# A change to a kernel

A Trainium2 kernel in Tile for eight cores. Each change is traced through the code before it is run; then its result is given, and at the end why.

## The inputs

From the reference program:

~~~python
D_MODEL = 2048
BATCH = 1
SEQ = 256
DEPTH = 1
DIFF_HEADS = 8
DIFF_HEAD_DIM = 64
DIFF_V_DIM = 2 * DIFF_HEAD_DIM
DIFF_WIDTH = DIFF_HEADS * DIFF_V_DIM
SWA_Q_HEADS = 16
SWA_KV_HEADS = 4
SWA_GROUP = SWA_Q_HEADS // SWA_KV_HEADS
SWA_HEAD_DIM = 64
SWA_WIDTH = SWA_Q_HEADS * SWA_HEAD_DIM
SWA_KV_WIDTH = SWA_KV_HEADS * SWA_HEAD_DIM
WINDOW = 128
Q_BLOCK = 128
D_FF = 5504
NORM_EPS = 1e-6
N_BRANCHES = 2
NEG_INF = -1e30
COL_SIZES = (DIFF_WIDTH, DIFF_WIDTH, DIFF_WIDTH, SWA_WIDTH, SWA_KV_WIDTH, SWA_KV_WIDTH, N_BRANCHES * D_MODEL)
IN_COLS = DIFF_WIDTH * 3 + SWA_WIDTH + 2 * SWA_KV_WIDTH + N_BRANCHES * D_MODEL
kernel_name = "hybrid_diffattn_swa_sink_gated_macaron"
_drawn_inputs = setup_float32
def setup_float32(seed: int = 0) -> dict:
    key = jax.random.key(0)
    ks = jax.random.split(key, 20)
    f32 = jnp.float32
    def w(k, shape, fan_in):
        return jax.random.normal(k, shape, f32) * (fan_in ** -0.5)
    def gain(k, dim):
        return 1.0 + 0.02 * jax.random.normal(k, (DEPTH, dim), f32)
    return {
        "x": jax.random.normal(ks[0], (BATCH, SEQ, D_MODEL), f32),
        "ffn1_norm_pre": gain(ks[1], D_MODEL),
        "ffn1_w_in": w(ks[2], (DEPTH, D_MODEL, 2 * D_FF), D_MODEL),
        "ffn1_w_out": w(ks[3], (DEPTH, D_FF, D_MODEL), D_FF),
        "ffn1_norm_post": gain(ks[4], D_MODEL),
        "mix_norm_pre": gain(ks[5], D_MODEL),
        "w_in": w(ks[6], (DEPTH, D_MODEL, IN_COLS), D_MODEL),
        "diff_lambda": 0.1 * jax.random.normal(ks[7], (DEPTH, 4, DIFF_HEAD_DIM), f32),
        "diff_subln": gain(ks[8], DIFF_V_DIM),
        "swa_sinks": 0.5 * jax.random.normal(ks[9], (DEPTH, SWA_Q_HEADS), f32),
        "w_branch_diff": w(ks[10], (DEPTH, DIFF_WIDTH, D_MODEL), DIFF_WIDTH),
        "w_branch_swa": w(ks[11], (DEPTH, SWA_WIDTH, D_MODEL), SWA_WIDTH),
        "w_out": w(ks[12], (DEPTH, D_MODEL, D_MODEL), D_MODEL),
        "mix_norm_post": gain(ks[13], D_MODEL),
        "ffn2_norm_pre": gain(ks[14], D_MODEL),
        "ffn2_w_in": w(ks[15], (DEPTH, D_MODEL, 2 * D_FF), D_MODEL),
        "ffn2_w_out": w(ks[16], (DEPTH, D_FF, D_MODEL), D_FF),
        "ffn2_norm_post": gain(ks[17], D_MODEL),
    }
def setup_float32(seed=0):
    import zlib
    import numpy as np
    out = dict(_drawn_inputs(seed))
    spreads = {}
    factors = {'ffn1_norm_pre': 3.036,
     'ffn1_norm_post': 4.606,
     'diff_subln': 11.218,
     'swa_sinks': 17.708,
     'mix_norm_post': 10.917,
     'ffn2_norm_pre': 18.579,
     'ffn2_norm_post': 117.278}
    for name, (base, spread) in spreads.items():
        noise = np.random.default_rng([zlib.crc32(name.encode()), seed]).standard_normal(out[name].shape)
        drawn = base * np.exp(spread * noise) if base else spread * noise
        out[name] = __import__('jax').numpy.asarray(drawn.astype(out[name].dtype))
    for name, factor in factors.items():
        out[name] = (out[name] * factor).astype(out[name].dtype)
    return out
def setup_inputs():
    return {k: jnp.asarray(v).astype(jnp.bfloat16) for k, v in setup_float32(0).items()}
~~~

## The kernel

This version passes the check below. Parts that the changes do not touch are left out, as marked.

~~~python
import math
import numpy as np
import concourse.bass as bass
from concourse import mybir
BF = mybir.dt.bfloat16
F32 = mybir.dt.float32
ACT = mybir.ActivationFunctionType
OP = mybir.AluOpType
AX = mybir.AxisListType
ET = mybir.EngineType
P = 128
NKT = 16
def pos(k):
    return (k % 2) * 8 + k // 2
DFF = 688
NJ = 6
EPS = 1e-6
ALL8 = ("core_a", "core_b", "hbm")
def input_shard_spec():
    return {
        "ffn1_w_out": (None, ALL8, None),
        "ffn2_w_out": (None, ALL8, None),
        "w_branch_diff": (None, None, ALL8),
        "w_branch_swa": (None, None, ALL8),
        "w_out": (None, ALL8, None),
        "swa_sinks": (None, ALL8),
    }
# ... lines 28 to 53 left out
def _own_sel():
    import ml_dtypes
    c = np.zeros((8, P, 16), np.float32)
    for r in range(8):
        for t in range(16):
            c[r, 16 * r + t, t] = 1.0
    return c.reshape(8 * P, 16).astype(ml_dtypes.bfloat16)
def kernel(tc, ins, outs):
    nc = tc.nc
    pid = nc.partition_id()
# ... lines 64 to 74 left out
    ):
        def pa(dtype=F32):
            return ps.tile([P, 512 if dtype == F32 else 1024], dtype, tag="a", bufs=6, name="pa")
        def po(dtype=F32):
            return ps.tile([P, 512 if dtype == F32 else 1024], dtype, tag="o", bufs=2, name="po")
        loads = []
        def ld(out, in_, depth=None):
            d = nc.sync.dma_start(out=out, in_=in_)
            if depth is not None and len(loads) >= depth:
                tc.add_manual_dep(d.ins, loads[-depth].ins.name,
                                  mybir.DependencyInfo(mybir.DependencyClass.Sync, mybir.DependencyReason.DATA),
                                  reason="bounded load queue")
            loads.append(d)
        cbf = per.tile([P, 1296], BF, name="cbf")
        graw = per.tile([80, 128], BF, name="graw")
        xr = [per.tile([P, 2048], BF, name=f"xr{h}") for h in range(2)]
        W1 = [per.tile([P, 2, 640], BF, name=f"w1_{k}") for k in range(NKT)]
        WR = per.tile([P, NKT, 2, 64], BF, name="wr")
        W2 = [per.tile([P, 2048], BF, name=f"w2_{j}") for j in range(NJ)]
        bias = per.tile([P, 3, 256], F32, name="bias")
        own = per.tile([P, 16], BF, name="own")
        subln = per.tile([P, 128], BF, name="subln")
        lamr = per.tile([P, 256], BF, name="lamr")
        snk = per.tile([P, 2], BF, name="snk")
        WM = [per.tile([P, 4, 1152], BF, name=f"wm{g}") for g in range(4)]
        WO = per.tile([P, 2, 2048], BF, name="wo")
        gains = per.tile([P, 96], F32, name="gains")
        gperm = per.tile([P, 96], F32, name="gperm")
        gpp = per.tile([P, 2, 16], F32, name="gpp")
        gfin = per.tile([P, 256], BF, name="gfin")
        XT = [per.tile([P, NKT, P], BF, name=f"xt{h}") for h in range(2)]
        RB = [per.tile([P, P], F32, name=f"rb{h}") for h in range(2)]
        RR0 = [per.tile([P, 1], F32, name=f"rr{h}") for h in range(2)]
        XRES = [per.tile([P, NKT, 16], F32, name=f"xres{h}") for h in range(2)]
        identf = per.tile([P, P], F32, name="identf")
        onesf = per.tile([P, P], F32, name="onesf")
        modf = per.tile([P, P], F32, name="modf")
        cst = per.tile([P, 4], F32, name="cst")
        KT = per.tile([P, 2, 2, P], BF, name="kt_all")
        QZ = [per.tile([P, 4, P], BF, name=f"qz{h}") for h in range(2)]
        VV = per.tile([P, 2, 192], BF, name="vv")
        GT = [per.tile([P, 4, P], F32, name=f"gt{h}") for h in range(2)]
        RCV = [per.tile([P, 2048], BF, name=f"rcv{h}") for h in range(2)]
        HB = [per.tile([P, 2048], BF, name=f"hb{h}") for h in range(2)]
        OBT = [per.tile([P, 2048], BF, name=f"ob{h}") for h in range(2)]
        RBX = [[per.tile([P, P], F32, name=f"rbx{s}{h}") for h in range(2)] for s in range(2)]
        OB = [t[:].rearrange("p (r f) -> p r f", r=8) for t in OBT]
        FB = HB
        YP = xr
        WB = [XT[i][:].rearrange("p k t -> p (k t)").rearrange("p (r c) -> p r c", r=8) for i in range(2)]
        ident, ones, sel = cbf[:, 0:128], cbf[:, 128:256], cbf[:, 256:272]
        selc = cbf[:, 272:1296].rearrange("p (c m) -> p c m", c=8)
        wz = per.tile([P, 512], BF, name="wz")
        nc.vector.memset(wz[:], 0.0)
        def warm(n):
            o = po()
            for _ in range(n):
                nc.tensor.matmul(o[:], wz[:, 0:P], wz[:], start=True, stop=True)
        nc.scalar.dma_start(out=graw[0:16, :], in_=ins["ffn1_norm_pre"][0, :].rearrange("(k d) -> k d", k=16))
        ld(cbf[:, 0:272], cbf_d[:, 0:272])
        for q in range(2):
            ld(xr[0][:, q * 1024:(q + 1) * 1024], x[0, 0:128, q * 1024:(q + 1) * 1024])
        for i, n in enumerate(["ffn1_norm_post", "mix_norm_pre", "mix_norm_post", "ffn2_norm_pre"]):
            nc.scalar.dma_start(out=graw[16 * i + 16:16 * i + 32, :], in_=ins[n][0, :].rearrange("(k d) -> k d", k=16))
        nc.scalar.preload_act_table_set("natural_log_exp_and_others")
        nc.gpsimd.memset(WR[:, :, :, 48:64], 0.0)
        for h in range(2):
            nc.gpsimd.memset(QZ[h][:].rearrange("p a t -> p (a t)"), 0.0)
        def load_w1(name, depth, mid=None):
            src = ins[name][0].rearrange("k (g c) -> k g c", g=2)
            rs = ins[name][0].rearrange("(k p) (g c) -> p k g c", p=P, g=2)
            for k in range(NKT):
                if depth is None:
                    ld(W1[k][:], src[k * P:(k + 1) * P, :, bass.ds(pid * DFF, 640)])
                else:
                    for g in range(2):
                        ld(W1[k][:, g, :], src[k * P:(k + 1) * P, g, bass.ds(pid * DFF, 640)], depth)
                if mid and k in mid:
                    mid[k]()
                if k in (10, 12):
                    g = (k - 10) // 2
                    ld(WR[:, :, g, 0:48], rs[:, :, g, bass.ds(pid * DFF + 640, 48)], depth)
        def load_w2(name, depth):
            w = 1024 if depth is None else 512
            for q in range(2048 // w):
                for j in range(NJ):
                    n = min(P, DFF - j * P)
                    cs = slice(q * w, q * w + w)
                    ld(W2[j][:n, cs], ins[name][0, j * P:j * P + n, cs], depth)
        def load_x1():
            ld(xr[1][:], x[0, 128:256, :])
            ld(own[:], own_d[bass.ds(pid * P, P), :])
        load_w1("ffn1_w_in", None, {1: load_x1})
        load_w2("ffn1_w_out", None)
        ld(lamr[:], ins["diff_lambda"].rearrange("o a d -> o (a d)").broadcast_to([P, 256]))
        ld(snk[:], ins["swa_sinks"][0:1, :].broadcast_to([P, 2]))
        ld(subln[:], ins["diff_subln"][0:1, :].broadcast_to([P, 128]))
        wi = ins["w_in"][0]
        half = pid // 2
        D, DG, DB = 4, 3, 4
        def load_qkv():
            for g in range(4):
                rows = wi[g * 512:(g + 1) * 512, :].rearrange("(k p) c -> p k c", p=P)
                for k in range(4):
                    ld(WM[g][:, k, 0:512].rearrange("p (s c) -> p s c", s=4),
                       rows[:, k, 0:4096].rearrange("p (s c) -> p s c", s=4)[:, :, bass.ds(pid * 128, 128)], D)
                for s in range(2):
                    ld(WM[g][:, :, 512 + 64 * s:576 + 64 * s], rows[:, :, bass.ds(half * 64 + (4096 + 256 * s), 64)], D)
        def load_gates():
            for g in range(4):
                rows = wi[g * 512:(g + 1) * 512, :].rearrange("(k p) c -> p k c", p=P)
                for s in range(2):
                    ld(WM[g][:, :, 640 + 256 * s:896 + 256 * s],
                       rows[:, :, bass.ds(pid * 256 + (4608 + 2048 * s), 256)], DG)
        def load_small():
            ld(bias[:].rearrange("p a b -> p (a b)"), bias_d[bass.ds(pid * P, P), :], D)
        def load_branch():
            for i, n in enumerate(["w_branch_diff", "w_branch_swa"]):
                for q in range(4):
                    ld(WB[i][:, 2 * q:2 * q + 2, :], ins[n][0, 256 * q:256 * q + 256, :].rearrange("(k p) c -> p k c", p=P), DB)
            for q in range(4):
                for j in range(2):
                    ld(WO[:, j, q * 512:(q + 1) * 512], ins["w_out"][0, j * P:(j + 1) * P, q * 512:(q + 1) * 512], DB)
        def load_late_small():
            ld(cbf[:, 272:1296], cbf_d[:, 272:1296], D)
            for c in range(8):
                ld(gfin[16 * c:16 * c + 16, :], ins["ffn2_norm_post"][0:1, 256 * c:256 * c + 256].broadcast_to([16, 256]), D)
# ... lines 202 to 204 left out
        GN = {n: i for i, n in enumerate(["pre1", "post1", "prem", "postm", "pre2"])}
        G1 = gains[:, 0:16]
        def gq(n):
            return gperm[:, 16 * GN[n]:16 * GN[n] + 16]
        for i, v in enumerate([EPS, math.log(0.5), math.log(0.8)]):
            nc.vector.memset(cst[:, i:i + 1], v)
        LB = {1.0: 0.0, 0.5: cst[:, 1:2], 0.8: cst[:, 2:3]}
        def rpow(dst, src, n, post):
            nc.scalar.activation(dst, src, ACT.Ln, bias=cst[:, 0:1], scale=1.0 / n)
            nc.scalar.activation(dst, dst, ACT.Exp, bias=LB[post], scale=-0.5)
        def sigm(dst, src):
            nc.vector.tensor_scalar(src, src, -43.0, None, OP.max)
            nc.scalar.activation(dst, src, ACT.Exp, scale=-1.0)
            nc.scalar.activation(dst, dst, ACT.Ln, bias=1.0)
            nc.scalar.activation(dst, dst, ACT.Exp, scale=-1.0)
# ... lines 220 to 223 left out
        def gains_rest():
            gp = po(BF)
            nc.tensor.transpose(gp[:, 0:80], graw[:], ident[0:80, 0:80])
            nc.vector.tensor_copy(gains[:, 16:80], gp[:, 16:80])
            nc.vector.tensor_copy(gperm[:, 0:80].rearrange("p (n j c) -> p n j c", n=5, j=2), gains[:, 0:80].rearrange("p (n c j) -> p n j c", n=5, j=2))
            nc.vector.tensor_tensor(gpp[:, 0, :], gq("post1"), gq("prem"), OP.mult)
            nc.vector.tensor_tensor(gpp[:, 1, :], gq("postm"), gq("pre2"), OP.mult)
# ... lines 231 to 241 left out
        def stage0_ss(h):
            ss = wk.tile([P, 1], F32, name="ss0")
            nc.scalar.activation(WO[:, h, :], xr[h][:], ACT.Square, accum_out=ss[:])
            rpow(RR0[h][:], ss[:], 2048, 1.0)
            return ss
        def stage0_s(h):
            dg = wk.tile([P, P], F32, bufs=1, name="dg")
            nc.vector.tensor_scalar(dg[:], identf[:], RR0[h][:], None, OP.mult)
            rp = po()
            nc.tensor.matmul(rp[:, 0:128], onesf[:], dg[:], start=True, stop=True)
            nc.scalar.copy(RB[h][:], rp[:, 0:128])
            op_ = po()
            for k in range(NKT):
                nc.tensor.matmul(op_[:, pos(k) * 16:(pos(k) + 1) * 16], xr[h][:, k * P:(k + 1) * P], own[:], start=True, stop=True)
            nc.scalar.copy(XRES[h][:].rearrange("p k t -> p (k t)"), op_[:, 0:256])
        class FfnIn:
            def __init__(self, xsrc):
                self.x = xsrc
                self.b = [pa() for _ in range(3)]
            def k(self, k):
                for t in range(10):
                    nc.tensor.matmul(
                        self.b[t // 4][:, (t % 4) * P:(t % 4 + 1) * P], W1[k][:, t % 2, (t // 2) * P:(t // 2 + 1) * P], self.x(k),
                        start=(k == 0 and t % 4 == 0), stop=(k == NKT - 1), skip_group_check=True)
            def rem(self):
                for k in range(NKT):
                    nc.tensor.matmul(self.b[2][:, 2 * P:3 * P], WR[:, k].rearrange("p g c -> p (g c)"), self.x(k),
                                     start=False, stop=(k == NKT - 1), skip_group_check=True)
            def silu(self, rb):
                hT = wk.tile([P, NJ, P], BF, tag="hT", name="hT")
                parts = []
                for b in range(2):
                    v = self.b[b][:].rearrange("p (j g t) -> p j g t", j=2, g=2)
                    parts.append((v[:, :, 0, :], v[:, :, 1, :], hT[:, 2 * b:2 * b + 2, :], P, 2))
                v = self.b[2][:].rearrange("p (j t) -> p j t", j=4)
                parts.append((v[:, 0:1, :], v[:, 1:2, :], hT[:, 4:5, :], P, 1))
                parts.append((v[0:48, 2:3, :], v[64:112, 2:3, :], hT[0:48, 5:6, :], 48, 1))
                self.hT = hT
                def fin(i, g1, th):
                    gg, uu, hh, n, c = parts[i]
                    nc.vector.tensor_tensor(th[:n], th[:n], g1[:n], OP.mult)
                    nc.vector.tensor_tensor(hh, uu, th[:n], OP.mult)
                prev = None
                for i, (gg, uu, hh, n, c) in enumerate(parts):
                    g1 = wk.tile([P, c, P], F32, tag=f"g1{i}", bufs=1, name="g1")
                    th = wk.tile([P, c, P], F32, tag=f"th{i}", bufs=1, name="th")
                    nc.vector.tensor_tensor(g1[:n], gg, rb[:n, :].unsqueeze(1).broadcast_to([n, c, P]), OP.mult)
                    sigm(th[:n], g1[:n])
                    if prev:
                        fin(*prev)
                    prev = (i, g1, th)
                    yield
                fin(*prev)
                yield
        with tc.collective(replica_groups=G8, shared_outs=[t[:] for t in [*RCV, *HB, *OBT, *RBX[0], *RBX[1]]], sems=26) as cc:
            sems = list(cc.sems)
            def send(dst, src, **kw):
                s = sems.pop(0)
                inc = cc.remote_dma_broadcast_einops(dst, src, remote_sem=s, **kw)
                cc.wait_inc(s, inc, acquire=[dst])
            def project(h, lhs, rhs, nk, rr, alloc):
                yp = YP[h]
                sc = rr if rr is not None else 1.0
                for c in range(8):
                    cs = slice(c * 256, c * 256 + 256)
                    o = alloc()
                    for j in range(nk):
                        nc.tensor.matmul(o[:, 0:256], lhs(j), rhs(j)[:, cs], start=(j == 0), stop=(j == nk - 1))
                        if j < nk - 1:
                            yield
                    if c % 2 == 0:
                        nc.vector.tensor_scalar(yp[:, cs], o[:, 0:256], sc, None, OP.mult)
                    else:
                        nc.scalar.mul(yp[:, cs], o[:, 0:256], sc)
                    if c in (3, 7):
                        hs = slice((c - 3) * 256, (c + 1) * 256)
                        send(RCV[h][:, hs], yp[:, hs], rearrange="R (S p) f -> S (R p) f")
                    yield
            def ffn_out(h, hT, rr):
                def kk(j):
                    return min(P, DFF - j * P)
                return project(h, lambda j: hT[:kk(j), j, :], lambda j: W2[j][:kk(j), :], NJ, rr, pa)
            def colsum(src):
                sq = wk.tile([P, 256], BF, tag="sq", name="sq")
                nc.scalar.activation(sq[:], src, ACT.Square)
                return sq
            def colsum_mm(sq):
                sp = pa()
                for k in range(NKT):
                    nc.tensor.matmul(sp[:, 0:16], ones, sq[:, k * 16:(k + 1) * 16], start=(k == 0), stop=(k == NKT - 1))
                return sp
            def b16(v):
                return v.unsqueeze(1).broadcast_to([P, NKT, 16])
            def bk(v):
                return v.unsqueeze(2).broadcast_to([P, NKT, 16])
            RRX = {}
            def chain(s, h, post, pre, scale):
                rcv = RCV[h]
                xgp = wk.tile([P, NKT, 16], F32, tag="xgp", name="xgp")
                nc.gpsimd.tensor_tensor(xgp[:], XRES[h][:], bk(gq(pre)), OP.mult)
                yield
                yt = pa()
                for k in range(NKT):
                    nc.tensor.matmul(yt[:, pos(k) * 16:(pos(k) + 1) * 16], rcv[:, k * P:(k + 1) * P], sel, start=True, stop=True)
                y3 = yt[:, 0:256].rearrange("p (k t) -> p k t", k=NKT)
                sq = colsum(yt[:, 0:256])
                yg = wk.tile([P, NKT, 16], F32, tag="yg", bufs=1, name="yg")
                nc.vector.tensor_tensor(yg[:], y3, bk(gpp[:, s, :]), OP.mult)
                yx = wk.tile([P, NKT, 16], F32, tag="yx", bufs=1, name="yx")
                nc.vector.tensor_tensor(yx[:], y3, bk(gq(post)), OP.mult)
                yield
                sp = colsum_mm(sq)
                r = wk.tile([P, 16], F32, tag="r", name="r")
                rpow(r[:], sp[:, 0:16], 2048, scale)
                nc.vector.tensor_tensor(yg[:], yg[:], b16(r[:]), OP.mult)
                hn = wk.tile([P, NKT, 16], BF, tag="hn", name="hn")
                nc.vector.tensor_tensor(hn[:], yg[:], xgp[:], OP.add)
                send(HB[h][:].rearrange("p (r f) -> p r f", r=8), hn[:].rearrange("p k t -> p (k t)"), repeat="R p f -> S p R f")
                nc.vector.tensor_tensor(yx[:], yx[:], b16(r[:]), OP.mult)
                nc.vector.tensor_tensor(XRES[h][:], yx[:], XRES[h][:], OP.add)
                sq2 = colsum(XRES[h][:].rearrange("p k t -> p (k t)"))
                yield
                sp2 = colsum_mm(sq2)
                r2 = wk.tile([P, 16], F32, tag="r2", name="r2")
                rpow(r2[:], sp2[:, 0:16], 2048, 1.0)
                send(RBX[s][h][:].rearrange("p (r f) -> p r f", r=8), r2[:], repeat="R p f -> S p R f")
                yield
                rp = pa()
                nc.tensor.matmul(rp[:, 0:1], RBX[s][h][0:1, :], onesf[0:1, 0:1], start=True, stop=True)
                rr = wk.tile([P, 2], F32, tag=f"rrx{s}", name="rr")
                nc.scalar.copy(rr[:, 0:1], rp[:, 0:1])
                nc.scalar.mul(rr[:, 1:2], rp[:, 0:1], 0.125)
                RRX[s, h] = rr
                yield
            def final_res(h):
                xt = pa()
                for j in range(2):
                    nc.tensor.transpose(xt[:, j * P:(j + 1) * P], XRES[h][:, j * 8:(j + 1) * 8, :].rearrange("p k t -> p (k t)"), identf[:])
                xf = wk.tile([P, NKT, 16], F32, tag="xgp", name="xf")
                nc.scalar.copy(xf[:].rearrange("p k t -> p (k t)"), xt[:, 0:256])
                return xf
            def final_norm(h, xf):
                rcv = RCV[h]
                yt = pa()
                for c in range(8):
                    nc.tensor.matmul(yt[:, 0:256], selc[:, c, :], rcv[:, c * 256:(c + 1) * 256], start=(c == 0), stop=(c == 7))
                jq = wk.tile([P, 256], BF, tag="sq", name="jq")
                sf = wk.tile([P, 1], F32, tag="sf", name="sf")
                nc.scalar.activation(jq[:], yt[:, 0:256], ACT.Square, accum_out=sf[:])
                yg = wk.tile([P, 256], F32, tag="yg", bufs=1, name="ygf")
                nc.vector.tensor_tensor(yg[:], yt[:, 0:256], gfin[:], OP.mult)
                yield
                sp = pa()
                nc.tensor.matmul(sp[:, 0:1], modf[:], sf[:], start=True, stop=True)
                r = wk.tile([P, 1], F32, tag="rf", name="rf")
                rpow(r[:], sp[:, 0:1], 2048, 0.5)
                xff = xf[:].rearrange("p k t -> p (k t)")
                fb3 = FB[h][:].rearrange("p (q c f) -> p q c f", q=2, c=8)
                od3 = out[0, h * P:(h + 1) * P, :].rearrange("t (c q f) -> t q c f", c=8, q=2)
                for q in range(2):
                    fs = slice(q * 128, q * 128 + 128)
                    xo = wk.tile([P, 128], BF, tag=f"xo{q}", name="xo")
                    nc.vector.scalar_tensor_tensor(xo[:], yg[:, fs], r[:], xff[:, fs], OP.mult, OP.add)
                    send(FB[h][:, q * 1024:(q + 1) * 1024], xo[:], repeat="R (c t) f -> S (R t) (c f)", sizes={"c": 8})
                    nc.sync.dma_start(out=od3[:, q], in_=fb3[:, q])
                yield
            def hsrc(h):
                return lambda k: HB[h][:].rearrange("p (r f) -> p r f", r=8)[:, :, pos(k) * 16:(pos(k) + 1) * 16]
            def wm(k):
                return WM[k // 4][:, k % 4, :]
            def mix_unit(o, col, h):
                hs = hsrc(h)
                for k in range(NKT):
                    nc.tensor.matmul(o, wm(k)[:, col:col + P], hs(k), start=(k == 0), stop=(k == NKT - 1))
                    if k == 7:
                        yield
            QV = {}
            def qkv(h):
                for br, (ck, cq) in enumerate(((128, 0), (512, 384))):
                    qk = pa()
                    QV[h, br] = qk
                    yield from mix_unit(qk[:, 0:P], ck, h)
                    yield
                    yield from mix_unit(qk[:, P:2 * P], cq, h)
                    nc.scalar.copy(QZ[h][0:64, 2 * br, :], qk[0:64, P:2 * P])
                    nc.scalar.copy(QZ[h][64:128, 2 * br + 1, :], qk[64:128, P:2 * P])
                    if br == 1:
                        vt = wk.tile([P, 2, P], BF, tag="vt", name="vt")
                        QV[h, 3] = vt
                        nc.scalar.copy(vt[64:128, 1, :], qk[64:128, 0:P])
                    yield
                v = pa()
                yield from mix_unit(v[:, 0:P], 256, h)
                nc.scalar.copy(vt[:, 0, :], v[:, 0:128])
                yield
            def k_evac(h, br):
                qk = QV[h, br]
                rb = RBX[0][h]
                if br == 0:
                    nc.vector.tensor_tensor(KT[:, 0, h, :], qk[:, 0:P], rb[:], OP.mult)
                else:
                    nc.vector.tensor_tensor(KT[0:64, 1, h, :], qk[0:64, 0:P], rb[0:64, :], OP.mult)
                    nc.vector.tensor_tensor(KT[64:128, 1, h, :], qk[0:64, 0:P], rb[0:64, :], OP.mult)
            def v_tr(h):
                vt = QV[h, 3]
                vp = pa(BF)
                nc.tensor.transpose(vp[:, 0:P], vt[:, 0, :], ident)
                nc.tensor.transpose(vp[:, P:P + 64], vt[64:128, 1, :], ident[64:128, 64:128])
                nc.scalar.mul(VV[:, h, :], vp[:, 0:192], RRX[0, h][:, 0:1])
            GP = {}
            def gates(h):
                for q in range(2):
                    g = pa()
                    GP[h, q] = g
                    for i in range(2):
                        yield from mix_unit(g[:, i * P:(i + 1) * P], 640 + (2 * q + i) * P, h)
                        yield
            def g_evac(h, q):
                rbb = RBX[0][h][:].unsqueeze(1).broadcast_to([P, 2, P])
                gt = GT[h][:, 2 * q:2 * q + 2, :]
                nc.vector.tensor_tensor(gt, GP[h, q][:, 0:2 * P].rearrange("p (a t) -> p a t", a=2), rbb, OP.mult)
                sigm(gt, gt)
            def attention(h):
                W = P * (h + 1)
                nb = h + 1
                bs = slice(256 - W, 256)
                pp = wk.tile([P, 4, 256], BF, tag="pp", bufs=1, name="pp")
                den = wk.tile([P, 4], F32, tag="den", name="den")
                nm = wk.tile([P, 4], F32, tag="nm", name="nm")
                for br in range(2):
                    s = pa()
                    s3 = s[:, 0:2 * W].rearrange("p (c k) -> p c k", c=2)
                    kk = KT[:, br, 0:nb, :].rearrange("p b t -> p (b t)")
                    for c in range(2):
                        nc.tensor.matmul(s3[:, c, :], QZ[h][:, 2 * br + c, :], kk, start=True, stop=True)
                    sb = wk.tile([P, 2, 256], F32, tag="sb", name="sb")
# ... lines 478 to 481 left out
                    if br == 1:
                        nc.vector.tensor_tensor(nmb, nmb, nsnk[:], OP.min)
                        es = wk.tile([P, 2], F32, tag="es", name="es")
# ... lines 485 to 488 left out
                    if br == 1:
                        nc.scalar.activation(es[:], es[:], ACT.Exp)
                    yield
                tp = [None, None]
                aT = wk.tile([P, 8, P], BF, tag="aT", bufs=1, name="aT")
                n = 2 * nb * P
                for br in range(2):
                    tp = pa(BF)
                    for c in range(2):
                        for b in range(nb):
# ... lines 499 to 507 left out
                rec = wk.tile([P, 4], F32, tag="rec", name="rec")
# ... lines 509 to 515 left out
                t1 = wk.tile([P, P], F32, tag="t1", bufs=1, name="t1")
                nc.scalar.mul(t1[:], o[:, 128:256], rec[:, 1:2])
                od = wk.tile([P, P], F32, tag="od", bufs=1, name="od")
                nc.vector.scalar_tensor_tensor(od[:], o[:, 0:128], rec[:, 0:1], t1[:], OP.mult, OP.add)
                jk = wk.tile([P, P], F32, tag="jk", bufs=1, name="jk")
                so = wk.tile([P, 1], F32, tag="so", name="so")
                nc.scalar.activation(jk[:], od[:], ACT.Square, accum_out=so[:])
                ro = wk.tile([P, 1], F32, tag="ro", name="ro")
                rpow(ro[:], so[:], 128, 0.8)
                on = wk.tile([P, 256], BF, tag="on", name="on")
# ... lines 526 to 532 left out
                oT = wk.tile([P, 256], BF, tag="oT", name="oT")
# ... lines 534 to 536 left out
            def branch(h):
                b = pa()
                for br in range(2):
                    for m in range(2):
                        i = 2 * br + m
                        for r in range(8):
                            nc.tensor.matmul(b[:, i * P:(i + 1) * P], WB[br][:, r, m * P:(m + 1) * P],
                                             OB[h][:, r, br * P:(br + 1) * P], start=(r == 0), stop=(r == 7))
                zz = wk.tile([P, 2, 256], F32, tag="sb", name="zz")
                nc.vector.tensor_tensor(zz[:].rearrange("p a t -> p (a t)"), b[:], GT[h][:].rearrange("p a t -> p (a t)"), OP.mult)
                zT = wk.tile([P, 2, P], BF, tag="zT", name="zT")
                nc.vector.tensor_tensor(zT[:].rearrange("p a t -> p (a t)"), zz[:, 0, :], zz[:, 1, :], OP.add)
                return zT
            def w_out(h, zT):
                return project(h, lambda j: zT[:, j, :], lambda j: WO[:, j, :], 2, None, pa)
            def drain(g):
                for _ in g:
                    pass
            def adv(g, n=1):
                for _ in range(n):
                    next(g)
            stage0_t(0)
            nc.vector.tensor_copy(identf[:], ident)
            nc.vector.tensor_copy(onesf[:], ones)
            stage0_ss(0)
            fa = FfnIn(lambda k: XT[0][:, k, :])
            fb = FfnIn(lambda k: XT[1][:, k, :])
            for k in range(10):
                fa.k(k)
                if k == 1:
                    stage0_t(1)
# ... lines 568 to 596 left out
            lamf = per.tile([P, 2, 64], F32, name="lamf")
            lv = lamr[:].rearrange("p (a b d) -> p a b d", a=2, b=2)
            lam2 = per.tile([P, 2], F32, name="lam2")
            lame = per.tile([P, 2], F32, name="lame")
            nlam = per.tile([P, 1], F32, name="nlam")
            snkf = per.tile([P, 2], F32, name="snkf")
            nsnk = per.tile([P, 2], F32, name="nsnk")
            def small_consts():
                nc.vector.tensor_tensor(lamf[:], lv[:, :, 0, :], lv[:, :, 1, :], OP.mult)
                nc.vector.tensor_reduce(lam2[:], lamf[:], axis=AX.X, op=OP.add)
                nc.scalar.activation(lame[:], lam2[:], ACT.Exp)
                nc.vector.scalar_tensor_tensor(nlam[:], lame[:, 1:2], -0.2, lame[:, 0:1], OP.add, OP.subtract)
                nc.vector.tensor_copy(snkf[:], snk[:])
                nc.vector.tensor_scalar(nsnk[:], snk[:], -1.0, None, OP.mult)
                nc.vector.tensor_copy(modf[:].rearrange("p (c t) -> p c t", c=8), sel.unsqueeze(1).broadcast_to([P, 8, 16]))
            oB = ffn_out(1, fb.hT, RR0[1][:])
            adv(oB, 6)
            small_consts()
            adv(oB, 9)
            next(cA)
            adv(oB, 6)
            next(cA)
            adv(oB, 16)
            next(cA)
            adv(oB, 11)
            load_w2("ffn2_w_out", DB)
            cB = chain(0, 1, "post1", "prem", 0.5)
            next(cB)
            qA, qB = qkv(0), qkv(1)
            aA, aB = attention(0), attention(1)
            gA, gB = gates(0), gates(1)
            adv(qA, 2)
            adv(qA, 2)
            k_evac(0, 0)
            next(cA)
            adv(qA, 2)
            next(aA)
            next(cB)
            adv(qA, 2)
            k_evac(0, 1)
            next(cB)
            next(aA)
            adv(qA, 2)
            next(aA)
            v_tr(0)
            adv(gA, 2)
            next(cB)
            next(aA)
            adv(gA, 1)
            next(aA)
            adv(gA, 1)
            g_evac(0, 0)
            adv(gA, 2)
            next(aA)
            adv(gA, 2)
            g_evac(0, 1)
            adv(qB, 4)
            k_evac(1, 0)
            next(cB)
            adv(qB, 1)
            next(aB)
            adv(qB, 3)
            k_evac(1, 1)
            zT = branch(0)
            next(aB)
            adv(qB, 2)
            next(aB)
            oA = w_out(0, zT)
            drain(oA)
            cA = chain(1, 0, "postm", "pre2", 1.0)
            next(cA)
            v_tr(1)
            next(aB)
            adv(gB, 1)
            next(aB)
            adv(gB, 3)
            next(cA)
            adv(gB, 1)
            next(aB)
            next(cA)
            adv(gB, 3)
            g_evac(1, 0)
            next(cA)
            g_evac(1, 1)
            zT = branch(1)
            oB = w_out(1, zT)
            drain(oB)
            cB = chain(1, 1, "postm", "pre2", 1.0)
            next(cB)
            fa = FfnIn(hsrc(0))
            fa_steps = {2: cA, 4: cB, 5: cB, 8: cB, 11: cB}
            for k in range(NKT):
                fa.k(k)
                if k in fa_steps:
                    next(fa_steps[k])
            fa.rem()
            drain(fa.silu(RBX[1][0]))
            fb = FfnIn(hsrc(1))
            for k in range(NKT):
                fb.k(k)
            fb.rem()
            oA = ffn_out(0, fa.hT, RRX[1, 0][:, 0:1])
            sB = fb.silu(RBX[1][1])
            adv(sB, 2)
# ... lines 701 to 705 left out
            xf0 = final_res(0)
            xf1 = final_res(1)
            oB = ffn_out(1, fb.hT, RRX[1, 1][:, 0:1])
            nA = final_norm(0, xf0)
            adv(oB, 20)
            next(nA)
            adv(oB, 10)
            next(nA)
            drain(oB)
            drain(final_norm(1, xf1))
~~~

## The check

Each version is built for the chip and then run in the instruction-level simulator with its race detector on. The run must end, and the outputs must be finite and agree with the reference within bounds. A version can fail by a data race, a semaphore race, a deadlock, NaN or inf, wrong values, a read of memory that it has not written, or a refusal by the build. The simulator fills memory that was never written with NaN and refuses most reads of bytes that still belong to an earlier tile. Tile gives a tile its slot at its first write; tiles of one tag take their slots in the order in which the code first writes them, while other ready work may be reordered; a deadlock over slots is found when the kernel is built.

## Change 1, to the kernel above

~~~diff
--- before.py
+++ after.py
@@ -88,7 +88,7 @@
         cbf = per.tile([P, 1296], BF, name="cbf")
         graw = per.tile([80, 128], BF, name="graw")
         xr = [per.tile([P, 2048], BF, name=f"xr{h}") for h in range(2)]
-        W1 = [per.tile([P, 2, 640], BF, name=f"w1_{k}") for k in range(NKT)]
+        W1 = [per.tile([P, 2, DFF], BF, name=f"w1_{k}") for k in range(NKT)]
         WR = per.tile([P, NKT, 2, 64], BF, name="wr")
         W2 = [per.tile([P, 2048], BF, name=f"w2_{j}") for j in range(NJ)]
         bias = per.tile([P, 3, 256], F32, name="bias")
@@ -124,12 +124,12 @@
         WB = [XT[i][:].rearrange("p k t -> p (k t)").rearrange("p (r c) -> p r c", r=8) for i in range(2)]
         ident, ones, sel = cbf[:, 0:128], cbf[:, 128:256], cbf[:, 256:272]
         selc = cbf[:, 272:1296].rearrange("p (c m) -> p c m", c=8)
-        wz = per.tile([P, 512], BF, name="wz")
-        nc.vector.memset(wz[:], 0.0)
+        wz = WO[:, 0, 0:512]
+        nc.vector.memset(wz, 0.0)
         def warm(n):
             o = po()
             for _ in range(n):
-                nc.tensor.matmul(o[:], wz[:, 0:P], wz[:], start=True, stop=True)
+                nc.tensor.matmul(o[:], wz[:, 0:P], wz, start=True, stop=True)
         nc.scalar.dma_start(out=graw[0:16, :], in_=ins["ffn1_norm_pre"][0, :].rearrange("(k d) -> k d", k=16))
         ld(cbf[:, 0:272], cbf_d[:, 0:272])
         for q in range(2):
@@ -137,23 +137,25 @@
         for i, n in enumerate(["ffn1_norm_post", "mix_norm_pre", "mix_norm_post", "ffn2_norm_pre"]):
             nc.scalar.dma_start(out=graw[16 * i + 16:16 * i + 32, :], in_=ins[n][0, :].rearrange("(k d) -> k d", k=16))
         nc.scalar.preload_act_table_set("natural_log_exp_and_others")
+        HT = [per.tile([P, NJ, P], BF, name=f"ht{h}") for h in range(2)]
         nc.gpsimd.memset(WR[:, :, :, 48:64], 0.0)
+        nc.gpsimd.memset(W2[5][:, :], 0.0)
+        for h in range(2):
+            nc.gpsimd.memset(HT[h][:, 5, :], 0.0)
         for h in range(2):
             nc.gpsimd.memset(QZ[h][:].rearrange("p a t -> p (a t)"), 0.0)
         def load_w1(name, depth, mid=None):
             src = ins[name][0].rearrange("k (g c) -> k g c", g=2)
-            rs = ins[name][0].rearrange("(k p) (g c) -> p k g c", p=P, g=2)
             for k in range(NKT):
                 if depth is None:
-                    ld(W1[k][:], src[k * P:(k + 1) * P, :, bass.ds(pid * DFF, 640)])
+                    ld(W1[k][:], src[k * P:(k + 1) * P, :, bass.ds(pid * DFF, DFF)])
                 else:
                     for g in range(2):
-                        ld(W1[k][:, g, :], src[k * P:(k + 1) * P, g, bass.ds(pid * DFF, 640)], depth)
+                        ld(W1[k][:, g, :], src[k * P:(k + 1) * P, g, bass.ds(pid * DFF, DFF)], depth)
                 if mid and k in mid:
                     mid[k]()
-                if k in (10, 12):
-                    g = (k - 10) // 2
-                    ld(WR[:, :, g, 0:48], rs[:, :, g, bass.ds(pid * DFF + 640, 48)], depth)
+        def pack_rem(k):
+            nc.gpsimd.tensor_copy(WR[:, k, :, 0:48], W1[k][:, :, 640:DFF])
         def load_w2(name, depth):
             w = 1024 if depth is None else 512
             for q in range(2048 // w):
@@ -166,12 +168,9 @@
             ld(own[:], own_d[bass.ds(pid * P, P), :])
         load_w1("ffn1_w_in", None, {1: load_x1})
         load_w2("ffn1_w_out", None)
-        ld(lamr[:], ins["diff_lambda"].rearrange("o a d -> o (a d)").broadcast_to([P, 256]))
-        ld(snk[:], ins["swa_sinks"][0:1, :].broadcast_to([P, 2]))
-        ld(subln[:], ins["diff_subln"][0:1, :].broadcast_to([P, 128]))
         wi = ins["w_in"][0]
         half = pid // 2
-        D, DG, DB = 4, 3, 4
+        D, DG, DB = 4, 4, 4
         def load_qkv():
             for g in range(4):
                 rows = wi[g * 512:(g + 1) * 512, :].rearrange("(k p) c -> p k c", p=P)
@@ -188,6 +187,9 @@
                        rows[:, :, bass.ds(pid * 256 + (4608 + 2048 * s), 256)], DG)
         def load_small():
             ld(bias[:].rearrange("p a b -> p (a b)"), bias_d[bass.ds(pid * P, P), :], D)
+            ld(lamr[:], ins["diff_lambda"].rearrange("o a d -> o (a d)").broadcast_to([P, 256]))
+            ld(snk[:], ins["swa_sinks"][0:1, :].broadcast_to([P, 2]))
+            ld(subln[:], ins["diff_subln"][0:1, :].broadcast_to([P, 128]))
         def load_branch():
             for i, n in enumerate(["w_branch_diff", "w_branch_swa"]):
                 for q in range(4):
@@ -255,8 +257,9 @@
                 nc.tensor.matmul(op_[:, pos(k) * 16:(pos(k) + 1) * 16], xr[h][:, k * P:(k + 1) * P], own[:], start=True, stop=True)
             nc.scalar.copy(XRES[h][:].rearrange("p k t -> p (k t)"), op_[:, 0:256])
         class FfnIn:
-            def __init__(self, xsrc):
+            def __init__(self, h, xsrc):
                 self.x = xsrc
+                self.hT = HT[h]
                 self.b = [pa() for _ in range(3)]
             def k(self, k):
                 for t in range(10):
@@ -268,7 +271,7 @@
                     nc.tensor.matmul(self.b[2][:, 2 * P:3 * P], WR[:, k].rearrange("p g c -> p (g c)"), self.x(k),
                                      start=False, stop=(k == NKT - 1), skip_group_check=True)
             def silu(self, rb):
-                hT = wk.tile([P, NJ, P], BF, tag="hT", name="hT")
+                hT = self.hT
                 parts = []
                 for b in range(2):
                     v = self.b[b][:].rearrange("p (j g t) -> p j g t", j=2, g=2)
@@ -276,15 +279,19 @@
                 v = self.b[2][:].rearrange("p (j t) -> p j t", j=4)
                 parts.append((v[:, 0:1, :], v[:, 1:2, :], hT[:, 4:5, :], P, 1))
                 parts.append((v[0:48, 2:3, :], v[64:112, 2:3, :], hT[0:48, 5:6, :], 48, 1))
-                self.hT = hT
                 def fin(i, g1, th):
                     gg, uu, hh, n, c = parts[i]
                     nc.vector.tensor_tensor(th[:n], th[:n], g1[:n], OP.mult)
                     nc.vector.tensor_tensor(hh, uu, th[:n], OP.mult)
                 prev = None
+                gs = wk.tile([P, 4, P], F32, tag="k2a", bufs=1, name="gs")
+                ts = wk.tile([P, 4, P], F32, tag="k2b", bufs=1, name="ts")
                 for i, (gg, uu, hh, n, c) in enumerate(parts):
-                    g1 = wk.tile([P, c, P], F32, tag=f"g1{i}", bufs=1, name="g1")
-                    th = wk.tile([P, c, P], F32, tag=f"th{i}", bufs=1, name="th")
+                    if i < 2:
+                        g1, th = gs[:, 2 * i:2 * i + 2, :], ts[:, 2 * i:2 * i + 2, :]
+                    else:
+                        g1 = wk.tile([P, c, P], F32, tag=f"g1{i}", bufs=1, name="g1")
+                        th = wk.tile([P, c, P], F32, tag=f"th{i}", bufs=1, name="th")
                     nc.vector.tensor_tensor(g1[:n], gg, rb[:n, :].unsqueeze(1).broadcast_to([n, c, P]), OP.mult)
                     sigm(th[:n], g1[:n])
                     if prev:
@@ -318,15 +325,13 @@
                         send(RCV[h][:, hs], yp[:, hs], rearrange="R (S p) f -> S (R p) f")
                     yield
             def ffn_out(h, hT, rr):
-                def kk(j):
-                    return min(P, DFF - j * P)
-                return project(h, lambda j: hT[:kk(j), j, :], lambda j: W2[j][:kk(j), :], NJ, rr, pa)
+                return project(h, lambda j: hT[:, j, :], lambda j: W2[j][:, :], NJ, rr, pa)
             def colsum(src):
                 sq = wk.tile([P, 256], BF, tag="sq", name="sq")
                 nc.scalar.activation(sq[:], src, ACT.Square)
                 return sq
             def colsum_mm(sq):
-                sp = pa()
+                sp = po()
                 for k in range(NKT):
                     nc.tensor.matmul(sp[:, 0:16], ones, sq[:, k * 16:(k + 1) * 16], start=(k == 0), stop=(k == NKT - 1))
                 return sp
@@ -340,7 +345,7 @@
                 xgp = wk.tile([P, NKT, 16], F32, tag="xgp", name="xgp")
                 nc.gpsimd.tensor_tensor(xgp[:], XRES[h][:], bk(gq(pre)), OP.mult)
                 yield
-                yt = pa()
+                yt = po()
                 for k in range(NKT):
                     nc.tensor.matmul(yt[:, pos(k) * 16:(pos(k) + 1) * 16], rcv[:, k * P:(k + 1) * P], sel, start=True, stop=True)
                 y3 = yt[:, 0:256].rearrange("p (k t) -> p k t", k=NKT)
@@ -366,7 +371,7 @@
                 rpow(r2[:], sp2[:, 0:16], 2048, 1.0)
                 send(RBX[s][h][:].rearrange("p (r f) -> p r f", r=8), r2[:], repeat="R p f -> S p R f")
                 yield
-                rp = pa()
+                rp = po()
                 nc.tensor.matmul(rp[:, 0:1], RBX[s][h][0:1, :], onesf[0:1, 0:1], start=True, stop=True)
                 rr = wk.tile([P, 2], F32, tag=f"rrx{s}", name="rr")
                 nc.scalar.copy(rr[:, 0:1], rp[:, 0:1])
@@ -387,7 +392,7 @@
                     nc.tensor.matmul(yt[:, 0:256], selc[:, c, :], rcv[:, c * 256:(c + 1) * 256], start=(c == 0), stop=(c == 7))
                 jq = wk.tile([P, 256], BF, tag="sq", name="jq")
                 sf = wk.tile([P, 1], F32, tag="sf", name="sf")
-                nc.scalar.activation(jq[:], yt[:, 0:256], ACT.Square, accum_out=sf[:])
+                RRX["sq", h] = nc.scalar.activation(jq[:], yt[:, 0:256], ACT.Square, accum_out=sf[:])
                 yg = wk.tile([P, 256], F32, tag="yg", bufs=1, name="ygf")
                 nc.vector.tensor_tensor(yg[:], yt[:, 0:256], gfin[:], OP.mult)
                 yield
@@ -396,15 +401,20 @@
                 r = wk.tile([P, 1], F32, tag="rf", name="rf")
                 rpow(r[:], sp[:, 0:1], 2048, 0.5)
                 xff = xf[:].rearrange("p k t -> p (k t)")
-                fb3 = FB[h][:].rearrange("p (q c f) -> p q c f", q=2, c=8)
-                od3 = out[0, h * P:(h + 1) * P, :].rearrange("t (c q f) -> t q c f", c=8, q=2)
+                xo = wk.tile([P, 256], BF, tag="xo", name="xo")
+                nc.vector.scalar_tensor_tensor(xo[:], yg[:], r[:], xff, OP.mult, OP.add)
                 for q in range(2):
-                    fs = slice(q * 128, q * 128 + 128)
-                    xo = wk.tile([P, 128], BF, tag=f"xo{q}", name="xo")
-                    nc.vector.scalar_tensor_tensor(xo[:], yg[:, fs], r[:], xff[:, fs], OP.mult, OP.add)
-                    send(FB[h][:, q * 1024:(q + 1) * 1024], xo[:], repeat="R (c t) f -> S (R t) (c f)", sizes={"c": 8})
-                    nc.sync.dma_start(out=od3[:, q], in_=fb3[:, q])
-                yield
+                    send(FB[h][:, q * 1024:(q + 1) * 1024], xo[64 * q:64 * q + 64, :], repeat="R (c t) f -> S (R t) (c f)", sizes={"c": 4})
+                    if h == 1:
+                        store(1, q)
+                yield
+            def store(h, q, after=None):
+                cs = slice(q * 1024, q * 1024 + 1024)
+                d = nc.sync.dma_start(out=out[0, h * P:(h + 1) * P, cs], in_=FB[h][:, cs])
+                if after is not None:
+                    tc.add_manual_dep(d.ins, after.ins.name,
+                                      mybir.DependencyInfo(mybir.DependencyClass.Sync, mybir.DependencyReason.DATA),
+                                      reason="store behind the last exchange")
             def hsrc(h):
                 return lambda k: HB[h][:].rearrange("p (r f) -> p r f", r=8)[:, :, pos(k) * 16:(pos(k) + 1) * 16]
             def wm(k):
@@ -432,6 +442,25 @@
                     yield
                 v = pa()
                 yield from mix_unit(v[:, 0:P], 256, h)
+                nc.scalar.copy(vt[:, 0, :], v[:, 0:128])
+                yield
+            def qkv_k(h):
+                hs = hsrc(h)
+                q0, q1, v = pa(), pa(), pa()
+                QV[h, 0], QV[h, 1] = q0, q1
+                cols = [(q0, 0, 128), (q0, P, 0), (q1, 0, 512), (q1, P, 384), (v, 0, 256)]
+                for k in range(NKT):
+                    for t, o, c in cols:
+                        nc.tensor.matmul(t[:, o:o + P], wm(k)[:, c:c + P], hs(k), start=(k == 0 and o == 0), stop=(k == NKT - 1), skip_group_check=True)
+                    if k < NKT - 1:
+                        yield
+                vt = wk.tile([P, 2, P], BF, tag="vt", name="vt")
+                QV[h, 3] = vt
+                nc.scalar.copy(QZ[h][0:64, 0, :], q0[0:64, P:2 * P])
+                nc.scalar.copy(QZ[h][64:128, 1, :], q0[64:128, P:2 * P])
+                nc.scalar.copy(QZ[h][0:64, 2, :], q1[0:64, P:2 * P])
+                nc.scalar.copy(QZ[h][64:128, 3, :], q1[64:128, P:2 * P])
+                nc.scalar.copy(vt[64:128, 1, :], q1[64:128, 0:P])
                 nc.scalar.copy(vt[:, 0, :], v[:, 0:128])
                 yield
             def k_evac(h, br):
@@ -465,7 +494,7 @@
                 W = P * (h + 1)
                 nb = h + 1
                 bs = slice(256 - W, 256)
-                pp = wk.tile([P, 4, 256], BF, tag="pp", bufs=1, name="pp")
+                pp = wk.tile([P, 4, 256], BF, tag="k2a", bufs=1, name="pp")
                 den = wk.tile([P, 4], F32, tag="den", name="den")
                 nm = wk.tile([P, 4], F32, tag="nm", name="nm")
                 for br in range(2):
@@ -490,7 +519,7 @@
                         nc.scalar.activation(es[:], es[:], ACT.Exp)
                     yield
                 tp = [None, None]
-                aT = wk.tile([P, 8, P], BF, tag="aT", bufs=1, name="aT")
+                aT = wk.tile([P, 8, P], BF, tag="k2b", bufs=1, name="aT")
                 n = 2 * nb * P
                 for br in range(2):
                     tp = pa(BF)
@@ -559,8 +588,10 @@
             nc.vector.tensor_copy(identf[:], ident)
             nc.vector.tensor_copy(onesf[:], ones)
             stage0_ss(0)
-            fa = FfnIn(lambda k: XT[0][:, k, :])
-            fb = FfnIn(lambda k: XT[1][:, k, :])
+            fa = FfnIn(0, lambda k: XT[0][:, k, :])
+            fb = FfnIn(1, lambda k: XT[1][:, k, :])
+            for k in range(NKT):
+                pack_rem(k)
             for k in range(10):
                 fa.k(k)
                 if k == 1:
@@ -610,89 +641,94 @@
                 nc.vector.tensor_scalar(nsnk[:], snk[:], -1.0, None, OP.mult)
                 nc.vector.tensor_copy(modf[:].rearrange("p (c t) -> p c t", c=8), sel.unsqueeze(1).broadcast_to([P, 8, 16]))
             oB = ffn_out(1, fb.hT, RR0[1][:])
+            adv(oB, 17)
+            next(cA)
             adv(oB, 6)
-            small_consts()
-            adv(oB, 9)
-            next(cA)
-            adv(oB, 6)
-            next(cA)
-            adv(oB, 16)
-            next(cA)
-            adv(oB, 11)
+            next(cA)
+            adv(oB, 12)
+            next(cA)
+            adv(oB, 13)
             load_w2("ffn2_w_out", DB)
             cB = chain(0, 1, "post1", "prem", 0.5)
             next(cB)
-            qA, qB = qkv(0), qkv(1)
+            qA, qB = qkv_k(0), qkv(1)
             aA, aB = attention(0), attention(1)
             gA, gB = gates(0), gates(1)
-            adv(qA, 2)
-            adv(qA, 2)
+            adv(qA, 8)
+            next(cA)
+            adv(qA, 4)
+            next(cB)
+            adv(qA, 3)
+            next(cB)
+            adv(qA, 1)
             k_evac(0, 0)
-            next(cA)
-            adv(qA, 2)
+            next(aA)
+            k_evac(0, 1)
             next(aA)
             next(cB)
-            adv(qA, 2)
-            k_evac(0, 1)
-            next(cB)
-            next(aA)
-            adv(qA, 2)
+            small_consts()
+            adv(qB, 2)
             next(aA)
             v_tr(0)
-            adv(gA, 2)
-            next(cB)
+            adv(qB, 2)
             next(aA)
-            adv(gA, 1)
-            next(aA)
-            adv(gA, 1)
-            g_evac(0, 0)
-            adv(gA, 2)
-            next(aA)
-            adv(gA, 2)
-            g_evac(0, 1)
-            adv(qB, 4)
             k_evac(1, 0)
             next(cB)
             adv(qB, 1)
+            next(aA)
+            adv(qB, 1)
+            adv(qB, 2)
+            k_evac(1, 1)
+            next(aA)
             next(aB)
-            adv(qB, 3)
-            k_evac(1, 1)
+            adv(qB, 2)
+            next(aB)
+            adv(gA, 4)
+            g_evac(0, 0)
+            next(aB)
+            v_tr(1)
+            adv(gA, 4)
+            g_evac(0, 1)
             zT = branch(0)
             next(aB)
-            adv(qB, 2)
+            adv(gB, 1)
             next(aB)
             oA = w_out(0, zT)
             drain(oA)
             cA = chain(1, 0, "postm", "pre2", 1.0)
             next(cA)
-            v_tr(1)
+            adv(gB, 2)
             next(aB)
             adv(gB, 1)
-            next(aB)
-            adv(gB, 3)
             next(cA)
             adv(gB, 1)
-            next(aB)
-            next(cA)
-            adv(gB, 3)
             g_evac(1, 0)
             next(cA)
+            adv(gB, 2)
+            next(cA)
+            adv(gB, 1)
             g_evac(1, 1)
             zT = branch(1)
             oB = w_out(1, zT)
             drain(oB)
             cB = chain(1, 1, "postm", "pre2", 1.0)
             next(cB)
-            fa = FfnIn(hsrc(0))
-            fa_steps = {2: cA, 4: cB, 5: cB, 8: cB, 11: cB}
+            fa = FfnIn(0, hsrc(0))
+            fb = FfnIn(1, hsrc(1))
+            for k in range(NKT):
+                pack_rem(k)
+            fa_steps = {2: cA, 5: cB, 6: cB, 8: cB, 10: cB}
+            nb = 0
             for k in range(NKT):
                 fa.k(k)
                 if k in fa_steps:
                     next(fa_steps[k])
+                if k >= 11:
+                    fb.k(nb)
+                    nb += 1
             fa.rem()
             drain(fa.silu(RBX[1][0]))
-            fb = FfnIn(hsrc(1))
-            for k in range(NKT):
+            for k in range(nb, NKT):
                 fb.k(k)
             fb.rem()
             oA = ffn_out(0, fa.hT, RRX[1, 0][:, 0:1])
@@ -707,9 +743,13 @@
             xf1 = final_res(1)
             oB = ffn_out(1, fb.hT, RRX[1, 1][:, 0:1])
             nA = final_norm(0, xf0)
+            nB = final_norm(1, xf1)
             adv(oB, 20)
             next(nA)
             adv(oB, 10)
             next(nA)
             drain(oB)
-            drain(final_norm(1, xf1))
+            next(nB)
+            store(0, 0, RRX["sq", 1])
+            store(0, 1, RRX["sq", 1])
+            next(nB)
~~~

### Trace

1. The diff, hunk by hunk.
 - `W1` grows to 688 columns; `wz` becomes `WO[:, 0, 0:512]`.
 - `HT` is two persistent tiles replacing the `hT` tag. `W2[5]` and `HT[h][:, 5, :]` are zeroed.
 - The WR loads go; `pack_rem` copies 48 columns from `W1`.
 - Loads of `lamr`, `snk`, `subln` move into `load_small`; DG goes 3 to 4.
 - `gs`/`ts` use tags `k2a`/`k2b`, shared with `pp`/`aT`.
 - `ffn_out` always uses 128 rows.
 - The chain's PSUM tiles move from tag "a" (6 slots) to "o" (2 slots).
 - `final_norm` makes one `xo` and sends partition halves; `store` is split out.
 - `qkv_k` accumulates five products across three banks.
 - The driver order changes: `small_consts`, qA/qB, aA/aB, gates, and fa/fb interleaving.

2. Space. `W1` adds 16*2*48*2 = 3072 bytes and `HT` adds 2*1536 = 3072. `wz` gives back 1024, the `hT` slots at least 1536, and sharing `k2a`/`k2b` with `pp`/`aT` gives back 4096. `gs` and `ts` (2048 each) equal the four old 1024-byte tiles. The total shrinks.

3. Does the 128-row product for j = 5 meet unwritten rows? `nc.gpsimd.memset(W2[5][:, :], 0.0)` precedes the loads, which write rows 0:48 only. `HT[h][:, 5, :]` is zeroed, and silu writes `hT[0:48, 5:6, :]`. Rows 48:128 contribute 0*0 in both FFNs.

4. WR. `pack_rem(k)` reads `W1[k][:, :, 640:DFF]`, two groups of 48, which the widened load writes; columns 48:64 come from the memset. Both operands are in SBUF, which GpSimd may access. The calls for FFN 1 follow `load_w1("ffn1_w_in", ...)`. The FFN 2 load call falls in unprinted lines, so its exact place is not visible. Tile orders the copies after loads already traced.

5. `wz` on `WO`: the memset writes 512 columns before any `warm`. `stage0_ss(0)` later overwrites them with finite squares, and the warm products are discarded. Tile tracks both accesses.

6. `qkv_k(0)`. At k = 0, `q0` column 0 has start true and clears its bank's bits. `q0` column P has start false and overwrites, since its bits are clear. At k = 7 all accumulate; at k = 15 they stop. `q1` behaves alike, and `v` has one group. The Trainium skill's PSUM page allows one start per bank with disjoint columns. Trips: 8+4+3+1 = 16 nexts against 15 yields plus the final one.

7. PSUM slots. `qkv_k` holds three of the six "a" slots, leaving three for attention and qB. The chain's `yt`, `sp`, `sp2`, `rp` are each consumed inside their own step, so two "o" slots rotate. In FFN 2, fa and fb take 3+3 = 6, while the interleaved chain steps need only "o". No cycle appears there.

8. Tags `k2a`/`k2b`. `pp` and `aT` of attention(0) come before those of attention(1): the sixth `next(aA)` precedes the first `next(aB)`. FFN 2 drains `fa.silu` before starting fb's. How FFN 1 interleaves its silus lies in unprinted lines.

9. Generator counts. oB: 17+6+12+13 = 48 = 8*6. qB: `k_evac(1, 0)` after 4, `k_evac(1, 1)` after 8, total 10. gA: `g_evac(0, 0)` after 4 and `g_evac(0, 1)` after 8. gB: 1+2+1+1 = 5 before `g_evac(1, 0)`, then 8 before `g_evac(1, 1)`. cA gets three nexts in oB and one in qA, as before. `RRX[0, 0]` is therefore set before attention starts, and `RRX[0, 1]` before `v_tr(1)`.

10. Remote overwrites. `chain(1, 0)` writes peers' `HB[0]` only after receiving `RCV[0]` from all; each core sends that after `branch(0)`, which needs `GT[0]` and so the end of gates(0). The same holds for `HB[1]` through `branch(1)`. The final `FB[0]` send follows a new `RCV[0]`, sent by every core after fa has read `HB[0]`.

11. Final send. `xo[64*q:64*q+64, :]` with c = 4, t = 16 gives (8*16) by (4*256) = 128 by 1024, equal to its destination. Row 16c+t carries column chunk c, so half q covers output columns 1024q onward, as `store` writes. The semaphores: 12 in projects, 8 in chains, 2 in attention (that send unprinted), 4 final, which is 26. `RRX["sq", 1]` is set by the first `next(nB)` before `store(0, 0, ...)` uses it.

12. `small_consts` is a moved writer: who fills `nsnk`, `snkf`, `nlam`, `modf`? Only it does: `nc.vector.tensor_scalar(nsnk[:], snk[:], -1.0, None, OP.mult)`. Before the change it ran during oB, ahead of every attention step. The new order is: `k_evac(0, 0)`, `next(aA)`, `k_evac(0, 1)`, `next(aA)`, `next(cB)`, `small_consts()`.

13. What do two nexts of aA trace? The first runs br = 0 to the printed `yield` closing the loop body. The second enters br = 1: scores, `sb`, then `nc.vector.tensor_tensor(nmb, nmb, nsnk[:], OP.min)`. That read is traced before any write of `nsnk`. Could an unprinted yield in lines 478 to 481 delay it? Those lines are left out. The printed yields give one stop per branch, and the driver agrees: `k_evac(0, 1)`, which writes the `KT` that br = 1 reads, sits directly before the second next, and `v_tr` directly before the fourth, in both versions. A middle yield would make the second next finish br = 0.

14. Can Tile repair the order? Dependencies follow traced program order, so the later write is ordered after the read, not before it. `nsnk` gets its slot at its first write, and none exists yet. The read therefore meets unwritten bytes, NaN in the simulator, or is refused as such. The sink term's `es` code is partly unprinted and may read `snkf` in the same way. `nlam` and `modf` are needed later and look safe.

15. Weighing. The PSUM moves, zero padding, exchange shapes and counts close. The early read of `nsnk` in the second attention step holds on every schedule, subject only to an unprinted yield. The forecast is a read of never-written memory at the sink minimum, ahead of any NaN reaching an output.

Verdict before the run: it reads memory that it has not written, or goes out of bounds (chance of passing: 24 in 100).

### Result

The version read memory that it had not written, or went out of bounds.

~~~text
concourse.bass_interp.WorkerFailure: Worker process crashed during simulation: 1 (exit code 1), 2 (exit code 1), 3 (exit code 1), 4 (exit code 1), 5 (exit code 1), 6 (exit code 1), 7 (exit code 1), 8 (exit code 1)
Worker 1 raised RuntimeError: Attempt to read data for sbuf tensor nsnk_962 (id: 99) accessed memory that's uninitialized
(The other workers' errors are in this exception's `raised`, and on stderr.)
~~~

## Trying a fix

Steps 12 to 14 found this fault: the uninitialized tensor nsnk_962 (id 99) that worker 1 reports is nsnk, and all 8 workers crash because each traces the second next(aA) before small_consts(). The repair traces all of small_consts before attention(0) starts.

~~~diff
--- before.py
+++ after.py
@@ -662,4 +662,5 @@
             next(cB)
             adv(qA, 1)
+            small_consts()
             k_evac(0, 0)
             next(aA)
@@ -667,5 +668,4 @@
             next(aA)
             next(cB)
-            small_consts()
             adv(qB, 2)
             next(aA)
~~~

The writes of nsnk and snkf now precede every attention step, so the sink reads depend on them. The tiles are persistent, so the move adds no slot, semaphore or byte. The loads of snk and lamr are likely traced in left-out lines before this point. The build already passed its slot check. What remains is a race or wrong value that the crash hid; the generator counts and exchanges recount cleanly. Chance of passing: 84 in 100.

The patched version passed the check.

The run confirms that reading `nsnk` unwritten was the fault, and that the moved loads of `snk` and `lamr` come early enough; the patched version was not run on a chip. The patch cures it and keeps the change except the late place of `small_consts()`. By the printed reader, a place between the first `next(aA)` and the second would also do (not run). The forecast guessed at left-out lines for the loads.

## Why change 1 failed

The check's rule decides: the bytes that a VectorE instruction takes as input must be written before they are read, and dependency tracking follows traced order, so a write traced later can only be held behind the read. Before the change, `small_consts()` stood within the steps of `oB`, ahead of any step of `aA`. A chip may be harmed too: the minimum would take whatever the SBUF bytes held, so `nmb` can be pulled down by an arbitrary value (not run).

The trace in hindsight. The forecast was right, by the right cause: steps 12 to 14 decided it, with the named tile `nsnk`.

Step 13 has false words. "sits directly before the second next" does not hold "in both versions": the earlier kernel has `next(cB)` between `k_evac(0, 1)` and that `next(aA)`. Nor does "`v_tr` directly before the fourth": `adv(gA, 2)` and `next(cB)` stand between there, and `adv(qB, 2)` in the changed version.

The counts of steps 6, 9 and 11 recount correctly (16; 48 and 10; 26). Step 13's one stop per branch rested partly on left-out lines; the message settles that `nsnk` was read unwritten. The printed code does not settle step 14's doubt about `snkf`, but the patched version writes it ahead of every attention step. Steps 4 and 8 leave unprinted order open; the pass of the patched version shows no fault there.

To carry over. When a call that writes constants is moved among hand-stepped generators, count the `next` calls ahead of its new place and find which step first reads each tile it writes.
